# A change to a kernel

A Trainium2 kernel in Tile. Each change is traced through the code before it is run; then its result is given, and at the end why.

## The inputs

From the reference program:

~~~python
D_MODEL = 1024
BATCH = 1
SEQ = 256
DEPTH = 2
CTX_LEN = 256
GRID_W = 64
N_HEADS = 8
Q_LORA = 384
KV_LORA = 256
QK_NOPE = 64
QK_ROPE = 32
V_DIM = 64
QK_DIM = QK_NOPE + QK_ROPE
ROPE_BASE = 10000.0
Q_BLOCK = 128
F_GROUPS = 4
F_GROUP_W = 128
F_WIDTH = F_GROUPS * F_GROUP_W
RNN_WIDTH = 512
RNN_HEADS = 8
RNN_BLOCK = RNN_WIDTH // RNN_HEADS
RNN_CONV = 4
LRU_C = 8.0
D_FF = 2816
FFN_CONV = 3
N_BRANCH = 3
N_MOD = 6
EPS = 1e-6
IN_SIZES = (Q_LORA, KV_LORA, QK_ROPE, F_WIDTH, RNN_WIDTH, RNN_WIDTH, N_BRANCH * D_MODEL)
D_IN = Q_LORA + KV_LORA + QK_ROPE + F_WIDTH + 2 * RNN_WIDTH + N_BRANCH * D_MODEL
kernel_name = 'hybrid_mla_fnet_rglru_prefix_dit'
_drawn_inputs = setup_inputs
def setup_inputs(seed: int = 0) -> dict:
    key = jax.random.key(seed)
    ks = jax.random.split(key, 40)
    f32 = jnp.float32
    L, D = DEPTH, D_MODEL
    def nrm(k, shape, scale):
        return jax.random.normal(k, shape, f32) * scale
    def gain(k, shape):
        return 1.0 + 0.02 * jax.random.normal(k, shape, f32)
    u = jax.random.uniform(ks[20], (L, 2, RNN_WIDTH), f32, 0.9, 0.999)
    s = u ** (1.0 / LRU_C)
    rg_lambda = jnp.log(s) - jnp.log1p(-s)
    return {
        'x': nrm(ks[0], (BATCH, SEQ, D), 1.0),
        'c': nrm(ks[1], (BATCH, D), 1.0),
        'ctx': nrm(ks[2], (BATCH, CTX_LEN, D), 1.0),
        'c_ctx': nrm(ks[3], (D,), 1.0),
        'w_ada': nrm(ks[4], (L, D, N_MOD * D), 0.02),
        'b_ada': nrm(ks[5], (L, N_MOD * D), 0.02),
        'norm_mix': gain(ks[6], (L, D)),
        'norm_ffn': gain(ks[7], (L, D)),
        'w_in': nrm(ks[8], (L, D, D_IN), D ** -0.5),
        'q_norm': gain(ks[9], (L, Q_LORA)),
        'kv_norm': gain(ks[10], (L, KV_LORA)),
        'w_uq': nrm(ks[11], (L, Q_LORA, N_HEADS, QK_DIM), Q_LORA ** -0.5),
        'w_ukv': nrm(ks[12], (L, KV_LORA, N_HEADS, QK_NOPE + V_DIM), KV_LORA ** -0.5),
        'w_o_attn': nrm(ks[13], (L, N_HEADS * V_DIM, D), (N_HEADS * V_DIM) ** -0.5),
        'w_o_fourier': nrm(ks[14], (L, F_WIDTH, D), F_WIDTH ** -0.5),
        'rnn_conv_w': nrm(ks[15], (L, RNN_CONV, RNN_WIDTH), RNN_CONV ** -0.5),
        'rnn_conv_b': nrm(ks[16], (L, RNN_WIDTH), 0.02),
        'rg_w_a': nrm(ks[17], (L, 2, RNN_HEADS, RNN_BLOCK, RNN_BLOCK), RNN_BLOCK ** -0.5),
        'rg_b_a': nrm(ks[18], (L, 2, RNN_WIDTH), 0.02),
        'rg_w_x': nrm(ks[19], (L, 2, RNN_HEADS, RNN_BLOCK, RNN_BLOCK), RNN_BLOCK ** -0.5),
        'rg_b_x': nrm(ks[21], (L, 2, RNN_WIDTH), 0.02),
        'rg_lambda': rg_lambda,
        'w_o_rnn': nrm(ks[22], (L, RNN_WIDTH, D), RNN_WIDTH ** -0.5),
        'w_out': nrm(ks[23], (L, D, D), D ** -0.5),
        'w_up': nrm(ks[24], (L, D, 2 * D_FF), D ** -0.5),
        'ffn_conv_w': nrm(ks[25], (L, FFN_CONV, 2 * D_FF), FFN_CONV ** -0.5),
        'ffn_conv_b': nrm(ks[26], (L, 2 * D_FF), 0.02),
        'w_down': nrm(ks[27], (L, D_FF, D), D_FF ** -0.5),
        'final_norm': gain(ks[28], (D,)),
    }
def setup_inputs(seed=0):
    import zlib
    import numpy as np
    out = dict(_drawn_inputs(seed))
    spreads = {}
    factors = {'norm_mix': 3.616,
     'norm_ffn': 5.232,
     'q_norm': 8.0,
     'kv_norm': 8.0,
     'rg_b_a': 8.0,
     'rg_b_x': 8.0,
     'ffn_conv_b': 5.361,
     'final_norm': 2.696}
    for name, (base, spread) in spreads.items():
        noise = np.random.default_rng([zlib.crc32(name.encode()), seed]).standard_normal(out[name].shape)
        drawn = base * np.exp(spread * noise) if base else spread * noise
        out[name] = __import__('jax').numpy.asarray(drawn.astype(out[name].dtype))
    for name, factor in factors.items():
        out[name] = (out[name] * factor).astype(out[name].dtype)
    return out
~~~

## The kernel

This version passes the check below. Parts that the changes do not touch are left out, as marked.

~~~python
import math
from contextlib import ExitStack, contextmanager
import numpy as np
import concourse.bass as bass
import concourse.tile as tile
from concourse import mybir
from concourse.masks import make_identity
from concourse._compat import with_exitstack
F32 = mybir.dt.float32
F32R = mybir.dt.float32r
AF = mybir.ActivationFunctionType
ALU = mybir.AluOpType
AX = mybir.AxisListType
P = 128
RATE = 0.5
ATT = dict(mm=3, sc=2, pt=1, pv=1)
AHEAD = 1
POOLJ = ()
CQ = 0
KP = 1
PRE = (0, 0)
FILLS = ({12: 1}, {2: 3, 6: 3})
D = 1024
SEQ = 256
CTX = 256
T = CTX + SEQ
DEPTH = 2
HEADS = 8
QL = 384
KVL = 256
NOPE = 64
ROPE = 32
VD = 64
HALF = SEQ // 2
GRID_W = 64
FG = 4
FW = 512
RNN = 512
DFF = 2816
NF = DFF // P
EPS = 1e-6
SCALE = (NOPE + ROPE) ** -0.5
C_CQ, C_CKV, C_KR, C_UF, C_UR, C_UG, C_GL = 0, 384, 640, 672, 1184, 1696, 2208
# ... lines 44 to 47 left out
    col = (pos % GRID_W).astype(np.float32)
# ... lines 49 to 65 left out
def backbone(ctx: ExitStack, tc: tile.TileContext, a: dict, out: bass.AP):
    nc = tc.nc
    const = ctx.enter_context(tc.tile_pool(name="const", bufs=1))
    par = ctx.enter_context(tc.tile_pool(name="par", bufs=2))
    small = ctx.enter_context(tc.tile_pool(name="small", bufs=4))
    wp = ctx.enter_context(tc.tile_pool(name="wp", bufs=3))
    count = [0]
    def nm(s):
        count[0] += 1
        return f"{s}_{count[0]}"
    where = {}
    def slot(s, tag="n", dtype=F32R, w=512):
        pool, bufs = where[tag]
        return pool.tile([P, w], dtype, tag=tag, name=nm(s), bufs=bufs)
    def pair(s, tag, w=512):
        return slot(s + "h", tag, w=w), slot(s + "l", tag, w=w)
    @contextmanager
    def phase(name, **tags):
        with tc.tile_pool(name=nm(name), bufs=1, reuse_waits="tile") as pool:
            was = {t: where.get(t) for t in tags}
            where.update({t: (pool, n) for t, n in tags.items()})
            yield
            where.update(was)
    bank_of = {}
    @contextmanager
    def banks(alias={}, **tags):
        with tc.tile_pool(name=nm("banks"), bufs=1, space=bass.MemoryType.PSUM, reuse_waits="tile") as pool:
            was = dict(bank_of)
            bank_of.update({t: (pool, t, n) for t, n in tags.items()})
            bank_of.update({t: (pool, u, tags[u]) for t, u in alias.items()})
            yield
            bank_of.clear()
            bank_of.update(was)
    def bank(s, tag=None):
        pool, t, n = bank_of[tag or s]
        return pool.tile([P, 512], F32, tag=t, name=nm(s), bufs=n)
    def mm(o, lhsT, rhs, start, stop):
        nc.tensor.matmul(o, lhsT, rhs, start=start, stop=stop)
    def gemm(o, parts):
        n = len(parts)
        for i, (wh, wl, xh, xl) in enumerate(parts):
            mm(o, wh, xh, i == 0, False)
            mm(o, wh, xl, False, False)
            mm(o, wl, xh, False, i == n - 1)
    def copy(eng, out, in_):
        if eng is nc.scalar:
            nc.scalar.copy(out, in_)
        else:
            eng.tensor_copy(out, in_)
    def split(hi, lo, src, lo_eng=None, hi_eng=None):
        copy(hi_eng or nc.scalar, hi, src)
        (lo_eng or nc.vector).tensor_tensor(lo, src, hi, op=ALU.subtract)
    def chunk(src, kt, c, tag="raw"):
        t = slot("raw", tag, F32, 2048)
        v = t[:, : kt * c].rearrange("p (k c) -> p k c", c=c)
        tc.keep_in_program_order(nc.sync.dma_start(v, src))
        return v
    def chain(*gens):
        for g in gens:
            yield from g
    ticks = []
    def load(src, kt, c):
        if ticks:
            ticks[0]()
        return chunk(src.rearrange("(k p) c -> p k c", p=P), kt, c)
    wmode = {"hi": [nc.scalar], "lo": [nc.vector], "n": 0}
    def wunit(kt, c):
        return [
            wp.tile([P, 1024], F32R, tag=t, name=nm(t))[:, : kt * c].rearrange("p (k c) -> p k c", c=c) for t in ("wh", "wl")
        ]
    def wsplit(h, lo, v):
        n = wmode["n"]
        split(h, lo, v, wmode["lo"][n % len(wmode["lo"])], wmode["hi"][n % len(wmode["hi"])])
    def unit(v):
        h, lo = wunit(v.shape[1], v.shape[2])
        wsplit(h, lo, v)
        wmode["n"] += 1
        return h, lo
    def columns(w, c0, c1):
        kt = w.shape[0] // P
        for c in range(c0, c1, 256):
            n = min(256, c1 - c)
            v = load(w[:, c : c + n], kt, n)
            for j in range(0, n, P):
                yield unit(v[:, :, j : j + P])
    def run(main, side=None, every=1):
        while True:
            left = side is not None and next(side, True) is None
            for _ in range(every):
                if next(main, True) is not None and not left:
                    return
    def zip_steps(*gens):
        for g in gens:
            yield from g
    ctx.enter_context(phase("all", h=16, n=3, s=2, acc=1, raw=3))
    ctx.enter_context(banks(dict(ss="e"), e=1))
    ident = const.tile([P, P], F32, tag="ident", name="ident")
    make_identity(nc, ident)
    ones = const.tile([P, P], F32, tag="ones", name="ones")
    nc.gpsimd.memset(ones, 1.0)
    eps = const.tile([P, 1], F32, tag="eps", name="eps")
    nc.gpsimd.memset(eps, EPS)
    crow = slot("crow", "s", F32)[0:16, 0:P]
    nc.sync.dma_start(crow[0:8, :], a["c_ctx"].rearrange("(r p) -> r p", p=P))
    nc.sync.dma_start(crow[8:16, :], a["c"].rearrange("b (r p) -> (b r) p", p=P))
    pc = bank("pc", "e")
    nc.tensor.transpose(pc[:, 0:16], crow, ident[0:16, 0:16])
    cvec = const.tile([P, 8, 32], F32, tag="cvec", name="cvec")
    nc.gpsimd.memset(cvec, 0.0)
    nc.scalar.activation(cvec[:, :, 0:2], pc[:, 0:16].rearrange("p (s k) -> p k s", s=2), AF.Silu)
    xr = [const.tile([P, T], F32, tag=f"xr{j}", name=f"xr{j}") for j in range(8)]
    def load_tokens():
        toks = [chunk(a[n][0].rearrange("(k p) c -> p k c", p=P), 2, D, "first") for n in ("ctx", "x")]
        for j in range(8):
            pt = bank("pt", "lat")
            for tt in range(4):
                nc.tensor.transpose(pt[:, tt * P : (tt + 1) * P], toks[tt // 2][:, tt % 2, j * P : (j + 1) * P], ident)
            copy((nc.vector, nc.scalar)[j % 2], xr[j], pt)
    def load_tables():
        for e in range(2):
            nc.gpsimd.dma_start(rope[e], a["rope"][e])
        nc.gpsimd.dma_start(s32[0], a["sel"])
    rope = [const.tile([P, T], F32, tag=f"rope{e}", name=f"rope{e}") for e in range(2)]
    s32 = []
    sel = const.tile([64, P], F32R, tag="sel", name="sel")
    def params(l, eng, tag="raw", w=2048):
        groups = [
            ("b_ada", a["b_ada"][l].rearrange("(r p) -> r p", p=P), 48),
            ("norm_mix", a["norm_mix"][l].rearrange("(r p) -> r p", p=P), 8),
            ("norm_ffn", a["norm_ffn"][l].rearrange("(r p) -> r p", p=P), 8),
            ("q_norm", a["q_norm"][l].rearrange("(r p) -> r p", p=P), 3),
# ... lines 197 to 204 left out
        fb = a["ffn_conv_b"][l].rearrange("(r p) -> r p", p=P)
        col = columns_of[l]
        packs = [groups[:2], groups[2:], [("fw01", fw[0:88], 88)], [("fw2", fw[88:132], 44), ("fb", fb, 44)]]
        rows4_all = slot("rows", tag, F32, w)
        rows4 = rows4_all[:, 0 : 4 * P].rearrange("p (i c) -> p i c", i=4)
        s32.append(rows4_all[0:64, 4 * P : 5 * P])
        def fetch(i):
            r = 0
            for name, src, k in packs[i]:
                eng.dma_start(rows4[r : r + k, i, :], src)
                r += k
        def spread_out(i):
            n = sum(g[2] for g in packs[i])
            pp = bank("pp", "e")
            tc.keep_in_program_order(nc.tensor.transpose(pp[:, 0:n], rows4[0:n, i, :], ident[0:n, 0:n]))
            cols = par.tile([P, n], F32, tag=f"cols{i}", name=nm("cols"))
            nc.vector.tensor_copy(cols, pp[:, 0:n])
            r = 0
            for name, src, k in packs[i]:
                col[name] = cols[:, r : r + k]
                r += k
        fetch(0)
        yield
        for i in range(1, 4):
            fetch(i)
        yield
        spread_out(0)
        yield
        for i in range(1, 4):
            spread_out(i)
        col["fw"] = [col["fw01"][:, 0:44], col["fw01"][:, 44:88], col["fw2"]]
        lam = col["lam"]
        sm = lambda s: small.tile([P, 8], F32, tag="sp", name=nm(s), bufs=8)
        neg = sm("neg")
# ... lines 239 to 243 left out
        d = sm("d")
        nc.vector.tensor_scalar(d, e, 2.0, None, op0=ALU.add)
        nc.vector.reciprocal(d, d)
        w = sm("w")
# ... lines 248 to 257 left out
        nc.vector.tensor_scalar(sp, neg, 0.0, None, op0=ALU.max)
        nc.vector.scalar_tensor_tensor(sp, acc, 2.0, sp, op0=ALU.mult, op1=ALU.add)
        cpos = par.tile([P, 8], F32, tag="cpos", name=nm("cpos"))
        nc.vector.tensor_scalar(cpos, sp, 8.0, None, op0=ALU.mult)
        cneg = par.tile([P, 8], F32, tag="cneg", name=nm("cneg"))
        nc.vector.tensor_scalar(cneg, sp, -8.0, None, op0=ALU.mult)
        col["cpos"], col["cneg"] = cpos, cneg
        yield
    def ada_steps(l, blk, col, res, tag="raw"):
        pa = bank("pa", "e")
        for k in range(8):
            v = chunk(a["w_ada"][l][k * P : (k + 1) * P, blk * 2048 : (blk + 1) * 2048].unsqueeze(1), 1, 2048, tag)
            for j in range(4):
                mm(pa[32 * j : 32 * j + 32, :], cvec[:, k, :], v[:, 0, 512 * j : 512 * (j + 1)], k == 0, k == 7)
            if k < 7:
                yield
        rows = slot("adar", "s", F32)
        nc.vector.tensor_copy(rows, pa)
        pt = bank("pt", "e")
        for q in range(4):
            nc.tensor.transpose(pt[:, q * P : (q + 1) * P], rows[:, q * P : (q + 1) * P], ident)
        view = pt.rearrange("p (q j r) -> p j q r", q=4, r=32)
        bias = col["b_ada"][:, blk * 16 : (blk + 1) * 16].rearrange("p (j q) -> p j q", q=4)
        for s in range(2):
            nc.vector.tensor_tensor(
                res[:, s, :].rearrange("p (j q) -> p j q", q=4), view[:, :, :, s], bias, op=ALU.add
            )
        yield
    def ada_half(l, blk, hf, col, res, tag):
        pa = bank("pa", "lat")[:, 0:256]
        w = a["w_ada"][l][:, blk * 2048 : (blk + 1) * 2048].rearrange("(i q p) (c f) -> p i q c f", p=P, q=2, c=2)
        for i in range(4):
            t = slot("raw", tag, F32, 2048).rearrange("p (q c f) -> p q c f", q=2, c=2)
            for q in range(2):
                tc.keep_in_program_order(nc.sync.dma_start(t[:, q], w[:, i, q, :, hf * 512 : (hf + 1) * 512]))
                for g in range(4):
                    c = slice((g % 2) * 256, (g % 2 + 1) * 256)
                    mm(pa[32 * g : 32 * g + 32, :], cvec[:, 2 * i + q, :], t[:, q, g // 2, c], i + q == 0, i + q == 4)
        yield
        rows = slot("adar", "s", F32)[:, 0:256]
        nc.scalar.copy(rows, pa)
        pt = bank("pt", "e")
        for q in range(2):
            nc.tensor.transpose(pt[:, q * P : (q + 1) * P], rows[:, q * P : (q + 1) * P], ident)
        view = pt[:, 0:256].rearrange("p (q c u r) -> p r c u q", q=2, c=2, u=2)
        split_cols = lambda x: x.rearrange("p (c h u q) -> p c h u q", c=2, h=2, u=2)[:, :, hf]
        bias = split_cols(col["b_ada"][:, blk * 16 : (blk + 1) * 16])
        for s in range(2):
            nc.vector.tensor_tensor(split_cols(res[:, s, :]), view[:, s], bias, op=ALU.add)
        yield
    def spread(steps, rate):
        n = [0.0]
        def tick():
            n[0] += rate
            while n[0] >= 1.0:
                n[0] -= 1.0
                next(steps, None)
        ticks[:] = [tick]
    def emit(steps, n=1 << 30):
        for _ in range(n):
            if next(steps, True):
                return
    def gains(scale, g, fs=(slice(0, 8),), t=None):
        if t is None:
            t = par.tile([P, 2, 8], F32, tag="gain", name=nm("gain"), bufs=2)
        for f in fs:
            gb = g[:, f].unsqueeze(1).to_broadcast([P, 2, f.stop - f.start])
            nc.vector.scalar_tensor_tensor(t[:, :, f], scale[:, :, f], 1.0, gb, op0=ALU.add, op1=ALU.mult)
        return t
    class SumSquares:
        def __init__(self, count, n, apart=1):
            self.summed, self.n, self.terms = count - apart, n, []
        def add(self, i, t, eng=nc.gpsimd, r=None):
            r = r or slice(0, self.n)
            apart = i - self.summed + 1
            if i == 0 or apart <= 0 or len(self.terms) == apart:
                sq = slot("sq", "s" if i else "acc", F32)
                if i == 0 or apart > 0:
                    self.terms.append(sq)
            else:
                sq = self.terms[apart]
            nc.scalar.activation(sq[:, r], t[:, r], AF.Square)
            if i > 0 and apart <= 0:
                eng.tensor_tensor(self.terms[0][:, r], self.terms[0][:, r], sq[:, r], op=ALU.add)
        def inv_rms(self, width, r=None):
# ... lines 343 to 349 left out
            r = small.tile([P, 4], F32, tag="r", name=nm("r"))[:, 0:ntt]
# ... lines 351 to 353 left out
            return r
        def inv_rms_rows(self, width, r=None):
            r = self.inv_rms(width, r)
            ntt = r.shape[1]
            rb = bank("rb")[:, 0 : ntt * P]
            for i in range(ntt):
                mm(rb[:, i * P : (i + 1) * P], r[:, i : i + 1].to_broadcast([P, P]), ident, True, True)
            return rb
    def modulate(j, h, r, rb, gain, shift):
        s, f = r.start // CTX, slot("hf", "n", F32)
        g, b = gain[:, s, j : j + 1], shift[:, s, j : j + 1]
        nc.vector.scalar_tensor_tensor(f[:, r], xr[j][:, r], g, rb, op0=ALU.mult, op1=ALU.mult)
        nc.scalar.activation(h[0][:, r], f[:, r], AF.Identity, bias=b)
        if j in POOLJ:
            nc.scalar.activation(f[:, r], f[:, r], AF.Identity, bias=b)
            nc.gpsimd.tensor_tensor(h[1][:, r], f[:, r], h[0][:, r], op=ALU.subtract)
        else:
            nc.vector.scalar_tensor_tensor(h[1][:, r], f[:, r], b, h[0][:, r], op0=ALU.add, op1=ALU.subtract)
    def streams(t0):
        return [slice(s * CTX, (s + 1) * CTX) for s in range(t0 // CTX, 2)]
    def modulated(hs, squares, t0, scale, col, shift, norm="norm_ffn"):
        rbs = []
        def emit_stream(r):
            rbs.append((r, squares.inv_rms_rows(D, slice(r.start - t0, r.stop - t0))))
            if r.stop == T:
                gain = gains(scale, col[norm])
                hs.extend(pair("h", "h") for _ in range(8))
                for r, rb in rbs:
                    for j, h in enumerate(hs):
                        modulate(j, h, r, rb, gain, shift)
        return emit_stream
    def normed(tiles, g, width, n, tag):
        sq = SumSquares(len(tiles), n)
        for i, t in enumerate(tiles):
            sq.add(i, t[:, 0:n], nc.vector)
        rb = sq.inv_rms_rows(width)
        res = []
        for i, t in enumerate(tiles):
            f = slot("nf", "n", F32)
            nc.vector.scalar_tensor_tensor(f[:, 0:n], t[:, 0:n], g[:, i : i + 1], rb, op0=ALU.mult, op1=ALU.mult)
            hi, lo = pair("n", tag, n)
            split(hi, lo, f[:, 0:n])
            res.append((hi, lo))
        return res
    def project(u, xs, r, parts=None, tag="mm"):
        hv, lv = u
        o = bank("proj", tag)[:, 0 : r.stop - r.start]
        for q in parts or [r]:
            oq = o[:, q.start - r.start : q.stop - r.start]
            gemm(oq, [(hv[:, k, :], lv[:, k, :], xs[k][0][:, q], xs[k][1][:, q]) for k in range(len(xs))])
        return o
    ALL = slice(0, T)
    def mixer(l, col, ada_cols, last, h, tiles_of, steps, squares, first, then, open_banks):
        t0 = CTX if last else 0
        W = T - t0
        NS = W // CTX
        X, Y = slice(t0, T), slice(0, W)
        w_in = a["w_in"][l]
        def latents():
            v2 = slot("raw", "raw", F32, 2048)[:, 0:1280].rearrange("p (k c) -> p k c", c=160)
            vs = []
            for half in range(2):
                r = slice(half * 512, (half + 1) * 512)
                vs.append(load(w_in[r, 0:512], 4, 512))
                nc.sync.dma_start(
                    v2[:, 4 * half : 4 * half + 4, :], w_in[r, 512:672].rearrange("(k p) c -> p k c", p=P)
                )
                yield
            parts = ((0, 0, P, ALL), (1, P, P, ALL), (0, P, 64, ALL), (2, 0, P, X), (2, P, P, X), (1, 0, P, X))
            os, us = [], []
            def units(half):
                uh, ul = wunit(4, 192)
                v = v2[:, 4 * half : 4 * half + 4, :]
                for d0, c0, w in ((0, 0, 160), (160, 144, 16), (176, 128, 16)):
                    wsplit(uh[:, :, d0 : d0 + w], ul[:, :, d0 : d0 + w], v[:, :, c0 : c0 + w])
                us[:] = [(uh, ul), unit(vs[half][:, :, 256:512]), unit(vs[half][:, :, 0:256])]
            def partial(half, i, q=None):
                ui, c0, m, r = parts[i]
                c, q = slice(c0, c0 + m), q or r
                o = os[i][:, q.start - r.start : q.stop - r.start]
                for k in range(4):
                    (hh, hl), first, end = h[4 * half + k], half == 0 and k == 0 and q.start == r.start, half == 1 and k == 3
                    mm(o, us[ui][0][:, k, c], hh[:, q], first, False)
                    mm(o, us[ui][0][:, k, c], hl[:, q], False, False)
                    mm(o, us[ui][1][:, k, c], hh[:, q], False, end)
            def evacuated(i, tag):
                t = slot("lr", tag, F32, parts[i][3].stop - parts[i][3].start)
                copy(nc.scalar, t, os[i])
                return t
            units(0)
            yield
            os[:] = [bank("lat")[0 : p[2], 0 : p[3].stop - p[3].start] for p in parts]
            tiles_of(0)
            yield
            tiles_of(1)
            for q in streams(0) if l else [ALL]:
                for i in range(6):
                    if q.start >= parts[i][3].start:
                        partial(0, i, q)
            yield
            units(1)
            for i in range(3):
                partial(1, i)
            ckv = [evacuated(1, "pt"), evacuated(0, "pt")]
            ckvn = normed(ckv, col["kv_norm"], KVL, T, "ckvn")
            pre = [value_weights(0)]
            for i in range(3, 6):
                partial(1, i)
            pre.append(query_weights(0))
            emit(steps, PRE[l])
            kf = slot("kf", "n", F32)
            nc.vector.tensor_tensor(kf[0:64, :], os[2], rope[1][0:64, :], op=ALU.mult)
            krh, krl = pair("kr", "pr")
            split(krh[0:64, :], krl[0:64, :], kf[0:64, :])
            o = bank("krot", "rb")
            mm(o, sel, krh[0:64, :], True, False)
            mm(o, sel, krl[0:64, :], False, True)
            keys = []
            for i in range(nkeys):
                two = []
                for e in range(2):
                    hi, lo = pair("k", "key")
                    r = slice(64, 128) if e == 0 else slice(0, 64)
                    if i == 0 or not KP:
                        split(hi[r, :], lo[r, :], o[r, :])
                    else:
                        for x, y in zip((hi, lo), keys[0][e]):
                            nc.gpsimd.tensor_copy(x[r, :], y[r, :])
                    two.append((hi, lo))
                keys.append(two)
            cq = [evacuated(i, "att") for i in (3, 4, 5)]
            lats.extend((cq, ckvn, keys, pre))
            yield
        def features(U, tag, where):
            for half in range(2):
                v = load(w_in[:, C_UF + half * 256 : C_UF + (half + 1) * 256], 8, 256)
# ... lines 490 to 506 left out
        def fourier(U):
# ... lines 508 to 516 left out
            def positions(two):
                o = bank("fa", "mg")
                for z, (g, s) in enumerate(two):
                    r = slice(g * P, (g + 1) * P)
                    gemm(
                        o[:, z * SEQ : (z + 1) * SEQ],
                        [(U[2 * s + k][0][:, r], U[2 * s + k][1][:, r], *dl[k]) for k in range(2)],
                    )
                ah, al = slot("ah", "hd"), slot("al", "gw")
                split(ah, al, o)
                return ah, al
# ... lines 528 to 555 left out
            return res
        def value_weights(hf):
            v = load(a["w_ukv"][l].rearrange("d h e -> d (h e)")[:, hf * 512 : (hf + 1) * 512], 2, 512)
            u = wunit(2, 512)
            v4, h4, l4 = [w.rearrange("p k (h e) -> p k h e", e=VD) for w in (v, *u)]
            for z in range(2):
                wsplit(h4[:, :, 4 * z : 4 * z + 4, :], l4[:, :, 4 * z : 4 * z + 4, :], v4[:, :, z::2, :])
            return u
        def query_weights(p):
            v = load(a["w_uq"][l].rearrange("d h e -> d (h e)")[:, p * 192 : (p + 1) * 192], 3, 192)
            u = wunit(3, 256)
            for d0, c0, w in (
                (0, 0, 96), (96, 80, 16), (112, 64, 16),
                (128, 160, 32), (160, 176, 16), (176, 160, 16), (192, 96, 64),
            ):
                wsplit(u[0][:, :, d0 : d0 + w], u[1][:, :, d0 : d0 + w], v[:, :, c0 : c0 + w])
            return u
        def attention(att, cq, ckvn, keys, pre, fill):
            vals, heads, cqn = {}, {}, []
            def values(hf, kvh, kvl):
                vals[hf] = []
                for tt in range(4):
                    r = slice(tt * P, (tt + 1) * P)
                    o = bank("v", "mm")[:, 0:256]
                    gemm(o, [(ckvn[k][0][:, r], ckvn[k][1][:, r], kvh[:, k, 256:], kvl[:, k, 256:]) for k in range(2)])
                    if tt % 2 == 0:
                        hi, lo = pair("v", "val")
                    c = slice((tt % 2) * 256, (tt % 2 + 1) * 256)
                    split(hi[:, c], lo[:, c], o)
                    vals[hf].append((hi[:, c], lo[:, c]))
            def nopes(p, kvh, kvl):
                o = bank("kn", "mm")
                c = slice((p % 2) * P, (p % 2 + 1) * P)
                gemm(o, [(kvh[:, k, c], kvl[:, k, c], *ckvn[k]) for k in range(2)])
                kp = keys[p % nkeys]
                split(kp[0][0][0:64, :], kp[0][1][0:64, :], o[0:64, :])
                split(kp[1][0][64:128, :], kp[1][1][64:128, :], o[64:128, :])
            def queries(p, qh, ql):
                for e in range(2):
                    c = slice(e * P, (e + 1) * P)
                    o = project((qh[:, :, c], ql[:, :, c]), cqn, Y)
                    f = slot("qf", "n", F32)
                    nc.vector.tensor_tensor(f[:, Y], o, rope[e][:, X], op=ALU.mult)
                    hi, lo = pair("q", "q", W)
                    split(hi, lo, f[:, Y], nc.gpsimd)
                    heads[p, e] = (hi, lo)
            def scores(p, e, s):
# ... lines 603 to 606 left out
                for i in range(2):
# ... lines 608 to 610 left out
                    mx = small.tile([P, 1], F32, tag="mx", name=nm("mx"))
                    nc.vector.reduce_max(mx, o, axis=AX.X)
                    nmx = small.tile([P, 1], F32, tag="nmx", name=nm("nmx"))
                    nc.vector.tensor_scalar(nmx, mx, -SCALE, None, op0=ALU.mult)
                    pr = slot("pr", "pr", F32)
                    sm = small.tile([P, 1], F32, tag="sm", name=nm("sm"))
                    nc.scalar.activation(pr[:, 0:nk], o, AF.Exp, bias=nmx, scale=SCALE, accum_out=sm)
                    rs = small.tile([P, 1], F32, tag="rs", name=nm("rs"))
# ... lines 619 to 683 left out
        def recurrent(res):
            cw, cb = col["conv_w"], col["conv_b"]
            def gate_weights(j):
                wh, wl = pair("gw", "gw")
                v = par.tile([P, 4, 64], F32, tag="rg", name=nm("rg"), bufs=1)
# ... lines 689 to 761 left out
        def merge(b, br, wo, gofs):
            for mp in range(4):
# ... lines 764 to 771 left out
                for z in range(2):
# ... lines 773 to 779 left out
                    elif b == 1:
                        nc.gpsimd.tensor_tensor(M[m], M[m], g, op=ALU.add)
                    else:
                        nc.vector.tensor_tensor(M[m], M[m], g, op=ALU.add)
                        hi, lo = slot("mh", "br", w=W), slot("ml", "att", w=W)
                        split(hi, lo, M[m])
                        merged.append((hi, lo))
                yield
        nkeys = 2
        def project_out():
            held = []
            for m, u in enumerate(columns(a["w_out"][l], 0, D)):
                held.append((m, u))
                if m < 6:
                    finish(held, merged, [Y], ada_cols[1][:, :, 0:8], t0, squares)
                elif m == 7:
                    first()
                    finish(held, merged, ranges(t0), ada_cols[1][:, :, 0:8], t0, squares, None, then)
        att, rnn, lats = [], [], []
        lat = latents()
        for _ in range(3):
            next(lat)
            yield
        lat_banks = open_banks()
        for _ in range(2):
            next(lat)
            yield
        U = []
        with phase("mix", att=8, **(dict(U=4) if last else {})):
            if last:
                tags = dict(key=8, val=4, cqn=6, ckvn=4, q=6, pr=4, pt=8)
            else:
                tags = dict(key=8, val=4, cqn=6, ckvn=4, q=4, pr=4, pt=6)
            with phase("mla", **tags):
                next(lat)
                lat_banks.close()
                with banks(dict(rb="mm", ss="mm"), **ATT):
                    fill = features(U, *(("U", "mm") if last else ("M", "mg")))
                    run(attention(att, *lats, fill))
                    if last:
                        emit(fill)
            tags = dict(M=8, br=12, sg=2, gw=2, u=3, ri=4, av=2, hd=2, ug=1)
            if last:
                tags.update(br=16, gw=4, u=4, ri=7, av=3, hd=4)
            with phase("branch", **tags), banks(dict(rb="rc", out="mg"), mg=3, rc=4):
                if not last:
                    emit(fill)
                four = fourier(U)
                wmode["hi"] = [nc.vector]
                if last:
# ... lines 830 to 836 left out
    def residual(m, o, gate, t0, q):
        for r in streams(t0):
            s, y = r.start // CTX, slice(r.start - t0, r.stop - t0)
            if q.start <= y.start < q.stop:
                nc.vector.scalar_tensor_tensor(
                    xr[m][:, r], o[:, y], gate[:, s, m : m + 1], xr[m][:, r], op0=ALU.mult, op1=ALU.add
                )
    def ranges(t0):
        return [slice(r.start - t0, r.stop - t0) for r in streams(t0)]
    def finish(held, xs, qs, gate, t0, squares, also=None, then=None):
        os = [bank("out")[:, 0 : T - t0] for _ in held]
        for q in qs:
            for (m, (uh, ul)), o in zip(held, os):
                gemm(o[:, q], [(uh[:, k, :], ul[:, k, :], xs[k][0][:, q], xs[k][1][:, q]) for k in range(len(xs))])
                residual(m, o, gate, t0, q)
                squares.add(m, xr[m][:, t0:], r=q)
                if also:
                    also(m)
            if then:
                then(slice(q.start + t0, q.stop + t0))
        held.clear()
    def ahead(units, n=1):
        return chain([next(units) for _ in range(n)], units)
    def ffn(l, col, ada_cols, last, h, ups, steps, squares, first, then):
        t0 = CTX if last else 0
        W = T - t0
        X, Y = slice(t0, T), slice(0, W)
# ... lines 864 to 869 left out
        def conv(o, f, name):
            c = slot(name, "c", F32, W)
            nc.scalar.activation(c, o, AF.Identity, scale=fw[1][:, f : f + 1], bias=fb[:, f : f + 1])
            c3, o3 = [x.rearrange("p (s t) -> p s t", t=CTX) for x in (c, o)]
            nc.vector.scalar_tensor_tensor(
                c3[:, :, 1:], o3[:, :, :255], fw[0][:, f : f + 1], c3[:, :, 1:], op0=ALU.mult, op1=ALU.add
            )
            nc.vector.scalar_tensor_tensor(
                c3[:, :, :255], o3[:, :, 1:], fw[2][:, f : f + 1], c3[:, :, :255], op0=ALU.mult, op1=ALU.add
            )
            return c
# ... lines 881 to 902 left out
        with phase("ffn", gT=32, c=8), banks(dict(out="mm"), mm=5, rb=2):
            for i in range(0, NF, 2):
                rs = streams(t0) if i == 0 else None
                us = [conv(project(next(ups), h, X, rs), i + z, "up") for z in range(2)]
                for z in range(2):
# ... lines 908 to 911 left out
                    split(hi, lo, g)
                    gT.append((hi, lo))
                if i == 12:
                    down(0, 14)
            down(14, NF)
        ticks.clear()
    fn = const.tile([P, 8], F32, tag="fn", name="fn")
    ys = []
    def to_tokens(j):
        if not ys:
            ys.extend([slot("y", "h", F32) for _ in range(2)] for _ in range(2))
        f = slot("yf", "n", F32)
        nc.vector.tensor_scalar(f[:, 0:SEQ], xr[j][:, CTX:], fn[:, j : j + 1], None, op0=ALU.mult)
        pt = bank("yt", "rb")
        for i in range(2):
            nc.tensor.transpose(pt[:, i * P : (i + 1) * P], f[:, i * P : (i + 1) * P], ident)
        for i in range(2):
            c = slice((j % 4) * P, (j % 4 + 1) * P)
            copy((nc.vector, nc.scalar)[i], ys[i][j // 4][:, c], pt[:, i * P : (i + 1) * P])
    columns_of = [{} for _ in range(DEPTH)]
    adas = [[par.tile([P, 2, 16], F32, tag=f"ada{b}", name=nm("ada")) for b in range(3)] for _ in range(DEPTH)]
    ada = lambda l, b: ada_steps(l, b, columns_of[l], adas[l][b])
    def latent_banks():
        stack = ExitStack()
        stack.enter_context(banks(lat=6, rb=1))
        return stack
    lat_banks = latent_banks()
    squares = SumSquares(8, T)
    h = [pair("h", "h") for _ in range(8)]
    first_n = []
    gain = par.tile([P, 2, 8], F32, tag="gain", name=nm("gain"), bufs=2)
    def first_tiles(half):
        gains(adas[0][0][:, :, 8:16], columns_of[0]["norm_mix"], (slice(4 * half, 4 * half + 4),), gain)
        shift = adas[0][0][:, :, 0:8]
        for j in range(4 * half, 4 * half + 4):
            (hi, lo), n0, hf = h[j], first_n[j], slot("hf", "n", F32)
            for s in range(2):
                q = slice(s * CTX, (s + 1) * CTX)
                g, b = gain[:, s, j : j + 1], shift[:, s, j : j + 1]
                nc.vector.tensor_scalar(hf[:, q], n0[:, q], g, b, op0=ALU.mult, op1=ALU.add)
                nc.scalar.activation(hi[:, q], n0[:, q], AF.Identity, scale=g, bias=b)
            nc.vector.tensor_tensor(lo, hf, hi, op=ALU.subtract)
    def first_up(l):
        ups.append(ahead(columns(a["w_up"][l], 0, DFF)))
    h_ffn, sq_ffn, ups, then = [], SumSquares(8, T, 2), [], []
    mix = mixer(0, columns_of[0], adas[0], False, h, first_tiles, chain(ada(0, 1), ada(0, 2)), sq_ffn, lambda: first_up(0), lambda r: then[0](r), lambda: lat_banks)
    with phase("start", first=9, rows=1):
        par0 = params(0, nc.gpsimd, "rows", 5 * P)
        load_tokens()
        next(par0)
        load_tables()
        next(par0)
        for j in range(8):
            squares.add(j, xr[j], nc.vector)
        halves = [ada_half(0, 0, hf, columns_of[0], adas[0][0], "first") for hf in range(2)]
        next(halves[0])
        next(mix)
        next(halves[1])
        next(mix)
        rb = squares.inv_rms_rows(D)
        for j in range(8):
            if j % 4 == 0:
                four = slot("n0", "first", F32, 2048)
            n0 = four[:, (j % 4) * T : (j % 4 + 1) * T]
            nc.vector.tensor_tensor(n0, xr[j], rb, op=ALU.mult)
            first_n.append(n0)
        next(par0)
        next(mix)
        emit(halves[0])
        next(mix)
        emit(halves[1])
        tc.keep_in_program_order(nc.vector.tensor_copy(sel, s32[0]))
        next(mix)
        emit(par0)
    then.append(modulated(h_ffn, sq_ffn, 0, adas[0][2][:, :, 0:8], columns_of[0], adas[0][1][:, :, 8:16]))
    emit(mix)
    def final_gains():
        rows = slot("fr", "s", F32)[0:8, 0:P]
        nc.gpsimd.dma_start(rows, a["final_norm"].rearrange("(r p) -> r p", p=P))
        yield
        pf = bank("pf", "e")
        tc.keep_in_program_order(nc.tensor.transpose(pf[:, 0:8], rows, ident[0:8, 0:8]))
        nc.vector.tensor_copy(fn, pf[:, 0:8])
        yield
    steps = chain(iter([None] * 3), params(1, nc.gpsimd), final_gains(), ada(1, 0))
    h_mix, sq_mix, cs = [], SumSquares(8, T, 2), adas[1]
    to_mix = modulated(h_mix, sq_mix, 0, cs[0][:, :, 8:16], columns_of[1], cs[0][:, :, 0:8], "norm_mix")
    steps_mix = chain(ada(1, 1), ada(1, 2))
    h_ffn1, sq_ffn, ups1 = [], SumSquares(8, T - CTX, 2), []
    to_ffn = modulated(h_ffn1, sq_ffn, CTX, cs[2][:, :, 0:8], columns_of[1], cs[1][:, :, 8:16])
    mix = mixer(
        1, columns_of[1], adas[1], True, h_mix, lambda half: None, steps_mix, sq_ffn,
        lambda: ups1.append(ahead(columns(a["w_up"][1], 0, DFF))), to_ffn, latent_banks,
    )
    ffn(0, columns_of[0], adas[0], False, h_ffn, ups, steps, sq_mix, lambda: [next(mix) for _ in range(3)], to_mix)
    emit(mix)
    squares = SumSquares(8, T - CTX, 2)
    ffn(1, columns_of[1], adas[1], True, h_ffn1, ups1, None, squares, None, None)
    r = squares.inv_rms(D)
    for z in range(2):
        for i in range(2):
# ... lines 1013 to 1017 left out
_INS = [
# ... lines 1019 to 1022 left out
def kernel(**inputs):
# ... lines 1024 to 1029 left out
    for n, v in data.items():
        arrays[f"in_{n}_dram"] = v
        aps[n] = nc.dram_tensor(f"in_{n}_dram", v.shape, mybir.dt.from_np(v.dtype), kind="ExternalInput").ap()
    out = nc.dram_tensor("out_0_dram", (1, SEQ, D), F32, kind="ExternalOutput").ap()
# ... lines 1034 to 1038 left out
~~~

## The check

Each version is built for the chip and then run in the instruction-level simulator with its race detector on. The run must end, and the outputs must be finite and agree with the reference within bounds. A version can fail by a data race, a semaphore race, a deadlock, NaN or inf, wrong values, a read of memory that it has not written, or a refusal by the build. The simulator fills memory that was never written with NaN and refuses most reads of bytes that still belong to an earlier tile. Tile gives a tile its slot at its first write; tiles of one tag take their slots in the order in which the code first writes them, while other ready work may be reordered; a deadlock over slots is found when the kernel is built.

## Change 1, to the kernel above

~~~diff
--- before.py
+++ after.py
@@ -15,6 +15,7 @@
 RATE = 0.5
 ATT = dict(mm=3, sc=2, pt=1, pv=1)
 AHEAD = 1
+FJ = (1, 3, 5)
 POOLJ = ()
 CQ = 0
 KP = 1
@@ -174,8 +175,16 @@
     nc.gpsimd.memset(cvec, 0.0)
     nc.scalar.activation(cvec[:, :, 0:2], pc[:, 0:16].rearrange("p (s k) -> p k s", s=2), AF.Silu)
     xr = [const.tile([P, T], F32, tag=f"xr{j}", name=f"xr{j}") for j in range(8)]
+    sums = small.tile([P, 2, 4], F32, tag="sums", name="sums", bufs=1)
     def load_tokens():
         toks = [chunk(a[n][0].rearrange("(k p) c -> p k c", p=P), 2, D, "first") for n in ("ctx", "x")]
+        for tt in range(4):
+            for z in range(2):
+                junk = slot("sq", "s", F32)
+                nc.scalar.activation(
+                    junk, toks[tt // 2][:, tt % 2, z * 512 : (z + 1) * 512], AF.Square,
+                    accum_out=sums[:, z, tt : tt + 1],
+                )
         for j in range(8):
             pt = bank("pt", "lat")
             for tt in range(4):
@@ -215,7 +224,7 @@
                 r += k
         def spread_out(i):
             n = sum(g[2] for g in packs[i])
-            pp = bank("pp", "e")
+            pp = bank("pp", "lat" if tag == "rows" and i == 0 else "e")
             tc.keep_in_program_order(nc.tensor.transpose(pp[:, 0:n], rows4[0:n, i, :], ident[0:n, 0:n]))
             cols = par.tile([P, n], F32, tag=f"cols{i}", name=nm("cols"))
             nc.vector.tensor_copy(cols, pp[:, 0:n])
@@ -283,24 +292,23 @@
                 res[:, s, :].rearrange("p (j q) -> p j q", q=4), view[:, :, :, s], bias, op=ALU.add
             )
         yield
-    def ada_half(l, blk, hf, col, res, tag):
-        pa = bank("pa", "lat")[:, 0:256]
-        w = a["w_ada"][l][:, blk * 2048 : (blk + 1) * 2048].rearrange("(i q p) (c f) -> p i q c f", p=P, q=2, c=2)
-        for i in range(4):
-            t = slot("raw", tag, F32, 2048).rearrange("p (q c f) -> p q c f", q=2, c=2)
-            for q in range(2):
-                tc.keep_in_program_order(nc.sync.dma_start(t[:, q], w[:, i, q, :, hf * 512 : (hf + 1) * 512]))
+    def ada_quarter(l, blk, part, col, res, tag):
+        o = bank("pa", ("e", "rb")[part % 2])
+        pa, pt = o[:, 0:P], o[:, P : 2 * P]
+        w = a["w_ada"][l][:, blk * 2048 : (blk + 1) * 2048].rearrange("(i q p) (c f) -> p i q c f", p=P, q=4, c=2)
+        for i in range(2):
+            t = slot("raw", tag, F32, 2048).rearrange("p (q c f) -> p q c f", q=4, c=2)
+            for q in range(4):
+                tc.keep_in_program_order(nc.sync.dma_start(t[:, q], w[:, i, q, :, part * 256 : (part + 1) * 256]))
                 for g in range(4):
-                    c = slice((g % 2) * 256, (g % 2 + 1) * 256)
-                    mm(pa[32 * g : 32 * g + 32, :], cvec[:, 2 * i + q, :], t[:, q, g // 2, c], i + q == 0, i + q == 4)
+                    c = slice((g % 2) * P, (g % 2 + 1) * P)
+                    mm(pa[32 * g : 32 * g + 32, :], cvec[:, 4 * i + q, :], t[:, q, g // 2, c], i + q == 0, i + q == 4)
         yield
-        rows = slot("adar", "s", F32)[:, 0:256]
+        rows = slot("adar", "s", F32)[:, 0:P]
         nc.scalar.copy(rows, pa)
-        pt = bank("pt", "e")
-        for q in range(2):
-            nc.tensor.transpose(pt[:, q * P : (q + 1) * P], rows[:, q * P : (q + 1) * P], ident)
-        view = pt[:, 0:256].rearrange("p (q c u r) -> p r c u q", q=2, c=2, u=2)
-        split_cols = lambda x: x.rearrange("p (c h u q) -> p c h u q", c=2, h=2, u=2)[:, :, hf]
+        nc.tensor.transpose(pt, rows, ident)
+        view = pt.rearrange("p (c u r) -> p r c u", c=2, u=2)
+        split_cols = lambda x: x.rearrange("p (c h u) -> p c h u", c=2, u=2)[:, :, part]
         bias = split_cols(col["b_ada"][:, blk * 16 : (blk + 1) * 16])
         for s in range(2):
             nc.vector.tensor_tensor(split_cols(res[:, s, :]), view[:, s], bias, op=ALU.add)
@@ -410,55 +418,95 @@
         X, Y = slice(t0, T), slice(0, W)
         w_in = a["w_in"][l]
         def latents():
-            v2 = slot("raw", "raw", F32, 2048)[:, 0:1280].rearrange("p (k c) -> p k c", c=160)
-            vs = []
-            for half in range(2):
-                r = slice(half * 512, (half + 1) * 512)
-                vs.append(load(w_in[r, 0:512], 4, 512))
-                nc.sync.dma_start(
-                    v2[:, 4 * half : 4 * half + 4, :], w_in[r, 512:672].rearrange("(k p) c -> p k c", p=P)
-                )
-                yield
-            parts = ((0, 0, P, ALL), (1, P, P, ALL), (0, P, 64, ALL), (2, 0, P, X), (2, P, P, X), (1, 0, P, X))
+            parts = ((P, ALL), (P, ALL), (64, ALL), (P, X), (P, X), (P, X))
             os, us = [], []
-            def units(half):
-                uh, ul = wunit(4, 192)
-                v = v2[:, 4 * half : 4 * half + 4, :]
-                for d0, c0, w in ((0, 0, 160), (160, 144, 16), (176, 128, 16)):
-                    wsplit(uh[:, :, d0 : d0 + w], ul[:, :, d0 : d0 + w], v[:, :, c0 : c0 + w])
-                us[:] = [(uh, ul), unit(vs[half][:, :, 256:512]), unit(vs[half][:, :, 0:256])]
-            def partial(half, i, q=None):
-                ui, c0, m, r = parts[i]
-                c, q = slice(c0, c0 + m), q or r
+            kn = 4 if l else 2
+            loaded = []
+            def load_rows(step):
+                r = slice(step * kn * P, (step + 1) * kn * P)
+                if l:
+                    if step == 0:
+                        loaded.append(slot("raw", "raw", F32, 2048)[:, 0:1280].rearrange("p (k c) -> p k c", c=160))
+                    loaded.append(load(w_in[r, 0:512], kn, 512))
+                    nc.sync.dma_start(
+                        loaded[0][:, 4 * step : 4 * step + 4, :], w_in[r, 512:672].rearrange("(k p) c -> p k c", p=P)
+                    )
+                else:
+                    loaded.append(load(w_in[r, 0:672], kn, 672))
+            def units(step):
+                if l:
+                    u = wunit(kn, 192)
+                    v = loaded[0][:, 4 * step : 4 * step + 4, :]
+                    pieces = [(u, ((0, 0, 160), (160, 144, 16), (176, 128, 16)), v)]
+                    pieces += [(wunit(kn, 256), ((0, c, 256),), loaded[1 + step]) for c in (256, 0)]
+                    where = ((0, 0), (1, P), (0, P), (2, 0), (2, P), (1, 0))
+                else:
+                    v = loaded[step]
+                    pieces = [
+                        (wunit(kn, 448), ((0, 512, 160), (160, 656, 16), (176, 640, 16), (192, 256, 256)), v),
+                        (wunit(kn, 256), ((0, 0, 256),), v),
+                    ]
+                    where = ((0, 0), (0, 320), (0, P), (1, 0), (1, P), (0, 192))
+                for u, cs, v in pieces:
+                    for d0, c0, w in cs:
+                        wsplit(u[0][:, :, d0 : d0 + w], u[1][:, :, d0 : d0 + w], v[:, :, c0 : c0 + w])
+                us[:] = [
+                    [x[:, :, c0 : c0 + m] for x in pieces[z][0]] for (z, c0), (m, r) in zip(where, parts)
+                ]
+            def partial(step, i, q=None):
+                r = parts[i][1]
+                q = q or r
                 o = os[i][:, q.start - r.start : q.stop - r.start]
-                for k in range(4):
-                    (hh, hl), first, end = h[4 * half + k], half == 0 and k == 0 and q.start == r.start, half == 1 and k == 3
-                    mm(o, us[ui][0][:, k, c], hh[:, q], first, False)
-                    mm(o, us[ui][0][:, k, c], hl[:, q], False, False)
-                    mm(o, us[ui][1][:, k, c], hh[:, q], False, end)
+                for k in range(kn):
+                    kk = step * kn + k
+                    hh, hl = h[kk]
+                    mm(o, us[i][0][:, k], hh[:, q], kk == 0 and q.start == r.start, False)
+                    mm(o, us[i][0][:, k], hl[:, q], False, False)
+                    mm(o, us[i][1][:, k], hh[:, q], False, kk == 7)
             def evacuated(i, tag):
-                t = slot("lr", tag, F32, parts[i][3].stop - parts[i][3].start)
+                r = parts[i][1]
+                t = slot("lr", tag, F32, r.stop - r.start)
                 copy(nc.scalar, t, os[i])
                 return t
-            units(0)
-            yield
-            os[:] = [bank("lat")[0 : p[2], 0 : p[3].stop - p[3].start] for p in parts]
-            tiles_of(0)
-            yield
-            tiles_of(1)
-            for q in streams(0) if l else [ALL]:
-                for i in range(6):
-                    if q.start >= parts[i][3].start:
-                        partial(0, i, q)
-            yield
-            units(1)
+            def open_sums():
+                os[:] = [bank("lat")[0:m, 0 : r.stop - r.start] for m, r in parts]
+            if l:
+                for step in range(2):
+                    load_rows(step)
+                    yield
+                units(0)
+                yield
+                open_sums()
+                yield
+                for q in streams(0):
+                    for i in range(6):
+                        if q.start >= parts[i][1].start:
+                            partial(0, i, q)
+                yield
+            else:
+                load_rows(0)
+                yield
+                for step in range(3):
+                    load_rows(step + 1)
+                    yield
+                    units(step)
+                    if step == 0:
+                        open_sums()
+                    tiles_of(step)
+                    for i in range(6):
+                        partial(step, i)
+                    yield
+                tiles_of(3)
+                yield
+            end = 8 // kn - 1
+            units(end)
             for i in range(3):
-                partial(1, i)
+                partial(end, i)
             ckv = [evacuated(1, "pt"), evacuated(0, "pt")]
             ckvn = normed(ckv, col["kv_norm"], KVL, T, "ckvn")
             pre = [value_weights(0)]
             for i in range(3, 6):
-                partial(1, i)
+                partial(end, i)
             pre.append(query_weights(0))
             emit(steps, PRE[l])
             kf = slot("kf", "n", F32)
@@ -797,11 +845,11 @@
                     finish(held, merged, ranges(t0), ada_cols[1][:, :, 0:8], t0, squares, None, then)
         att, rnn, lats = [], [], []
         lat = latents()
-        for _ in range(3):
+        for _ in range(3 if l else 0):
             next(lat)
             yield
         lat_banks = open_banks()
-        for _ in range(2):
+        for _ in range(2 if l else 8):
             next(lat)
             yield
         U = []
@@ -936,52 +984,55 @@
         stack.enter_context(banks(lat=6, rb=1))
         return stack
     lat_banks = latent_banks()
-    squares = SumSquares(8, T)
     h = [pair("h", "h") for _ in range(8)]
     first_n = []
     gain = par.tile([P, 2, 8], F32, tag="gain", name=nm("gain"), bufs=2)
-    def first_tiles(half):
-        gains(adas[0][0][:, :, 8:16], columns_of[0]["norm_mix"], (slice(4 * half, 4 * half + 4),), gain)
+    def first_tiles(part):
+        gains(adas[0][0][:, :, 8:16], columns_of[0]["norm_mix"], (slice(2 * part, 2 * part + 2),), gain)
         shift = adas[0][0][:, :, 0:8]
-        for j in range(4 * half, 4 * half + 4):
+        for j in range(2 * part, 2 * part + 2):
             (hi, lo), n0, hf = h[j], first_n[j], slot("hf", "n", F32)
             for s in range(2):
                 q = slice(s * CTX, (s + 1) * CTX)
                 g, b = gain[:, s, j : j + 1], shift[:, s, j : j + 1]
                 nc.vector.tensor_scalar(hf[:, q], n0[:, q], g, b, op0=ALU.mult, op1=ALU.add)
                 nc.scalar.activation(hi[:, q], n0[:, q], AF.Identity, scale=g, bias=b)
-            nc.vector.tensor_tensor(lo, hf, hi, op=ALU.subtract)
+            (nc.gpsimd if j in FJ else nc.vector).tensor_tensor(lo, hf, hi, op=ALU.subtract)
     def first_up(l):
         ups.append(ahead(columns(a["w_up"][l], 0, DFF)))
     h_ffn, sq_ffn, ups, then = [], SumSquares(8, T, 2), [], []
     mix = mixer(0, columns_of[0], adas[0], False, h, first_tiles, chain(ada(0, 1), ada(0, 2)), sq_ffn, lambda: first_up(0), lambda r: then[0](r), lambda: lat_banks)
-    with phase("start", first=9, rows=1):
+    with phase("start", first=7, n0=2, rows=1):
         par0 = params(0, nc.gpsimd, "rows", 5 * P)
         load_tokens()
         next(par0)
         load_tables()
         next(par0)
-        for j in range(8):
-            squares.add(j, xr[j], nc.vector)
-        halves = [ada_half(0, 0, hf, columns_of[0], adas[0][0], "first") for hf in range(2)]
-        next(halves[0])
+        r = small.tile([P, 4], F32, tag="r", name=nm("r"))
+        nc.vector.tensor_tensor(r, sums[:, 0, :], sums[:, 1, :], op=ALU.add)
+        nc.scalar.activation(r, r, AF.Sqrt, bias=eps, scale=1.0 / D)
+        nc.vector.reciprocal(r, r)
+        quarters = [ada_quarter(0, 0, part, columns_of[0], adas[0][0], "first") for part in range(4)]
         next(mix)
-        next(halves[1])
-        next(mix)
-        rb = squares.inv_rms_rows(D)
+        rb = bank("rb")
+        for i in range(4):
+            mm(rb[:, i * P : (i + 1) * P], r[:, i : i + 1].to_broadcast([P, P]), ident, True, True)
         for j in range(8):
             if j % 4 == 0:
-                four = slot("n0", "first", F32, 2048)
+                four = slot("n0", "n0", F32, 2048)
             n0 = four[:, (j % 4) * T : (j % 4 + 1) * T]
             nc.vector.tensor_tensor(n0, xr[j], rb, op=ALU.mult)
             first_n.append(n0)
+        next(quarters[0])
         next(par0)
+        for part in range(3):
+            next(mix)
+            next(quarters[part + 1])
+            emit(quarters[part])
+            next(mix)
+        emit(quarters[3])
         next(mix)
-        emit(halves[0])
-        next(mix)
-        emit(halves[1])
         tc.keep_in_program_order(nc.vector.tensor_copy(sel, s32[0]))
-        next(mix)
         emit(par0)
     then.append(modulated(h_ffn, sq_ffn, 0, adas[0][2][:, :, 0:8], columns_of[0], adas[0][1][:, :, 8:16]))
     emit(mix)
~~~

### Trace

1. The diff, in order.
   - `FJ = (1, 3, 5)`: picks gpsimd for three `lo` subtracts.
   - `sums` [P, 2, 4] in `small`; eight Square activations with `accum_out` over `toks`; junk in tag `s`.
   - `spread_out`: pack 0 of the `rows` caller moves from bank `e` to `lat`.
   - `ada_half` becomes `ada_quarter`: banks `e`/`rb`, tag `first`, `pa` and `pt` in one bank.
   - `latents`: layer 0 has four steps of two k-tiles; layer 1 keeps two of four. Tags `raw`, `wh`, `wl`, banks `lat`.
   - `mixer`: 0 and 8 advances in layer 0; 3 and 2 in layer 1.
   - `first_tiles`: two tiles per call. Phase `start`: `first=7, n0=2`. The prologue is reordered, and `SumSquares` there goes.

2. Sum of squares. `accum_out=sums[:, z, tt : tt + 1]` runs for tt 0..3 and z 0..1, so all 8 columns are written before `nc.vector.tensor_tensor(r, sums[:, 0, :], sums[:, 1, :], op=ALU.add)`. Does the accumulator need a zeroed target? The softmax line `accum_out=sm` uses a freshly taken tile with no printed memset, and the activation-table page of the Trainium skill describes the accumulator as the engine's own, summing fp32 results along the free dim. Token 128·tt+p sits at partition p of `toks[tt // 2][:, tt % 2]`, since the load is `(k p) c`. Two halves of 512 cover D = 1024. Then sqrt(sum/1024 + eps) and the reciprocal follow. `eps` is memset far above. The reads of `r` are in-place and tracked.

3. Broadcast of `r`. `mm(rb[:, i * P ...], r[:, i : i + 1].to_broadcast([P, P]), ident, True, True)` gives out[m, n] = Σk r[k]·ident[k, n] = r[n], so column 128·i+n holds the factor of that token. `inv_rms_rows` has the same form. Four start flags share a bank, but none of these columns is accumulated again. Closed.

4. Generator counts. Layer 0 `latents` yields once after `load_rows(0)`, twice per step for three steps, and once after `tiles_of(3)`: 1 + 6 + 1 = 8. `range(2 if l else 8)` matches. The prologue calls `next(mix)` once, then twice in each of three trips, then once: 8. The ninth resume comes from `emit(mix)` and reaches `next(lat)` inside phase `mla`, where the tags `pt`, `ckvn` and `key` exist. Layer 1 yields after two loads and after `units(0)`: 3, equal to `[next(mix) for _ in range(3)]`; then 2 more with banks open. `par0` yields after pack 0's fetch, after the other fetches, and after `spread_out(0)`, then runs out in `emit(par0)`. No count is off.

5. Who writes before each `first_tiles(part)`? Trip 0: `next(mix)` loads rows 1; `next(quarters[1])`; `emit(quarters[0])` writes `res`; the next `next(mix)` runs `units(0)`, `tiles_of(0)` and the partials. Trip 2 emits quarter 2 before `tiles_of(2)`. `emit(quarters[3])` precedes the `tiles_of(3)` call. `b_ada` and `norm_mix` are pack 0, `groups[:2]`, spread by the third `next(par0)` before trip 0. The entries of `first_n` all exist before that too.

6. Quarter indexing. Matmul g reads weight column c·1024 + part·256 + u·128 + f, with c = g // 2 and u = g % 2. After the transpose it is at `pt[f, 32g + s]`. `view` is `p (c u r) -> p r c u`, and `split_cols` is index 8c + 2·part + u. For part 3, g = 3: column 1024 + 768 + 128 = 1920 = 15·128, and 8 + 6 + 1 = 15. `first_tiles(3)` reads scale 8 + 6..7 and shift 6..7, exactly what quarter 3 wrote. Rows are `4 * i + q` over i 0..1, q 0..3. Start is at i + q == 0 only; stop at i + q == 4 only at (1, 3). The slot is 4·2·256 = 2048 elements.

7. Does the transpose into the bank of `pa` spoil the sum? It clears the bank's written bits, not its data, as the PSUM page of the Trainium skill states for `first_mm`. It also needs `rows`, which is `nc.scalar.copy(rows, pa)`, and that follows the last accumulation. Each quarter's transpose therefore comes after its sum is closed and read, and the same-bank accesses are chained by data.

8. PSUM slots: e 1 + lat 6 + rb 1 = 8 banks. Tag `e`: pc, quarter 0, quarter 2, then three packs; quarter 0 is emitted in trip 0, before quarter 2 starts in trip 1. Tag `rb`: rb, quarter 1, quarter 3, later `krot` or the kv norm; all `n0` multiplies are emitted before quarter 1. Tag `lat`: eight token banks, `pp`, six sums. `pp` is taken at the third `next(par0)`, before `open_sums` fills all six, and is read by the copy at once. Could putting pack 0 in `e` have mattered? Quarter 0 holds `e` at that point and waits for its bias; the new `lat` tag avoids that cycle.

9. SBUF slots. `first=7`: two toks and eight quarter tiles; tile 8 (quarter 2's second) reuses a toks slot, whose readers are all earlier. `n0=2` holds both groups of four for j 0..7 until `tiles_of(3)`, still inside the phase. 7 + 2 equals the old 9 slots of 8 KiB. Tag `raw`: the fourth load needs `loaded[0]`, read in `units(0)`, emitted before `load_rows(3)`. In layer 1 it holds v2 and two loads: three, and the next comes after `units(1)`. Tag `s`: junk and `rows` are short-lived.

10. `wp`, three slots. Layer 0 takes two per step; `units(1)` second piece waits on `partial(0)`, already emitted. `value_weights(0)` is the ninth and takes the slot of a tile of step 2 whose partials precede it; the live step-3 pieces are not needed. `query_weights(0)` comes after `partial(end, 3..5)`. In layer 1 the order 192, 256, 256 matches the removed `us`. Sizes: 2·448 = 896 and 4·256 = 1024, both at most 1024.

11. Column placement, layer 0: piece 0 holds 512..671, 656..671, 640..655, then 256..511 from offset 192. Part 1 at 320 is column 384, the first latent half; part 5 at 192 is column 256; part 0 is 512; part 2 at 128 is 640 with its rotated copy; parts 3 and 4 are 0 and 128. All agree with the old table. `where` inside `units` is local and does not hide the dict that `slot` uses.

12. Partials: `kk == 0` starts and `kk == 7` stops each of the six sums, each in its own bank; `h[2·step + k]` is filled by `tiles_of(step)` just before, and `h[6..7]` by `tiles_of(3)` before `units(3)`. In layer 1 the per-stream start rule is the old one. The gpsimd subtract for j 1, 3, 5 has only SBUF operands, which the engine may touch.

13. Left-out lines: parts of `params` and of `inv_rms` are not printed; neither is altered beyond the bank name.

14. Weighing: no fault was found. The riskiest new access is quarter 0 and quarter 2 sharing the single `e` bank with data held across a yield; `emit(quarters[part])` in the trip before closes it, along with the `lat` tag for pack 0. The forecast is that the version should pass.

Verdict before the run: it passes the check (chance of passing: 88 in 100).

### Result

The version passed the check.

## Why change 1 passed

A near version deadlocked:

~~~text
DeadlockException: Deadlock detected!
Tile pp_57_281 (needed by I-282, InstMatmult from kernel.py::228) is waiting for a slot of tag 'e' of pool 'banks_2' (bufs=1); all of that tag's slots are held by pa_54_238.
Tile wh_83_456 (needed by I-466, InstTensorCopy from kernel.py::113) is waiting for a slot of tag 'wh' of pool 'wp' (bufs=3); all of that tag's slots are held by wh_64_335, wh_66_337, wh_81_454.
Tile pa_88_519 (needed by I-522, InstMatmult from kernel.py::104) is waiting for a slot of tag 'rb' of pool 'banks_11' (bufs=1); all of that tag's slots are held by pa_60_287.
[cut]
~~~

From that version to this one:

~~~diff
--- before.py
+++ after.py
@@ -225,5 +225,5 @@
         def spread_out(i):
             n = sum(g[2] for g in packs[i])
-            pp = bank("pp", "e")
+            pp = bank("pp", "lat" if tag == "rows" and i == 0 else "e")
             tc.keep_in_program_order(nc.tensor.transpose(pp[:, 0:n], rows4[0:n, i, :], ident[0:n, 0:n]))
             cols = par.tile([P, n], F32, tag=f"cols{i}", name=nm("cols"))
~~~

The place most likely to break was the first parameter pack. `next(quarters[0])` comes before the third `next(par0)`. By then quarter 0 holds the only `e` bank through `o = bank("pa", ("e", "rb")[part % 2])`. It lets go only after `nc.vector.tensor_tensor(split_cols(res[:, s, :]), view[:, s], bias, op=ALU.add)`, because `view` lies in the same tile. `bias` comes from `col["b_ada"]`, which `spread_out(0)` fills from `pp`.

With `pp` on `e`, each tile waits for the other. The near version's message shows this: `pp_57_281` waits for tag `e`, held by `pa_54_238`. The entries for `wh_83_456`, waiting on `wp`, and `pa_88_519`, behind `pa_60_287`, are likely consequences.

The line `bank("pp", "lat" if tag == "rows" and i == 0 else "e")` breaks the cycle. `lat` has six slots; the eight token banks drain into `xr`, and `pp` is copied out before `open_sums` needs all six. Packs 1 to 3 stay on `e`, but `emit(par0)` runs after `emit(quarters[3])`, so every quarter has finished.

The deciding rule comes from the message and the code: a tile cannot get its first write while all `bufs` slots of its tag are held by other tiles. In the old kernel `pa` sat on `lat` and left `e` free for `pp`.

On a chip. No chip run of this version is shown, and a pass in the simulator leaves that open.

The trace in hindsight. Step 8 decided it: it asked whether pack 0 could have stayed in `e`, saw that quarter 0 holds that bank while waiting for its bias, and closed it by the `lat` tag. The near run confirms that cycle. The recounts agree: 8 advances in layer 0, 1 + 6 + 1 = 8 PSUM banks, 7 + 2 = 9 SBUF slots, column 1920 = 15·128. Step 13 sets aside the left-out lines of `params` and `inv_rms`. The pass settles, for the simulator, step 2's doubt about a zeroed accumulator target and, at the build, the slot orders of steps 9 and 10.

To carry over. When a change moves a held accumulator onto a single-slot PSUM tag, check whether anything that must run before its release, here the bias it is added to, first needs a tile of that same tag.
